# A change to a kernel

A Trainium2 kernel in raw Bass. Each change is traced through the code before it is run; then its result is given, and at the end why.

## The inputs

From the reference program:

~~~python
D_MODEL = 1024
BATCH = 1
SEQ = 1024
DEPTH = 2
GRID_W = 64
CTX_LEN = 256
NORM_EPS = 1e-6
ROPE_BASE = 10000.0
NEG_INF = -1e30
A_HEADS = 8
A_KV_HEADS = 2
A_HEAD_DIM = 64
A_WINDOW = 128
A_BLOCK = 128
B_HEADS = 4
B_HEAD_DIM = 128
B_CONV = 3
B_CHUNK = 64
C_HEADS = 16
C_NOPE = 64
C_ROPE = 32
C_V = 64
C_Q_RANK = 384
C_KV_RANK = 256
C_QBLOCK = 128
FFN_HIDDEN = ((8 * D_MODEL + 3 * 256 - 1) // (3 * 256)) * 256
A_Q_W = A_HEADS * A_HEAD_DIM
A_KV_W = A_KV_HEADS * A_HEAD_DIM
B_W = B_HEADS * B_HEAD_DIM
AB_SIZES = (A_Q_W, A_KV_W, A_KV_W, 3 * B_W, B_W, 2 * B_HEADS, 2 * B_HEADS)
AB_IN = sum(AB_SIZES)
AB_SPLITS = tuple(int(s) for s in np.cumsum(AB_SIZES)[:-1])
AB_OUT = A_Q_W + B_W
C_IN = C_Q_RANK + C_KV_RANK + C_ROPE
C_SPLITS = (C_Q_RANK, C_Q_RANK + C_KV_RANK)
C_OUT = C_HEADS * C_V
kernel_name = "hybrid_dit_swa_gdn_mla"
_drawn_inputs = setup_inputs
def setup_inputs(seed: int = 0) -> dict:
    key = jax.random.key(seed)
    ks = jax.random.split(key, 24)
    n_even = (DEPTH + 1) // 2
    n_odd = DEPTH // 2
    f32 = jnp.float32
    def nrm(k, shape, fan_in):
        return jax.random.normal(k, shape, f32) * fan_in ** -0.5
    dt = jnp.exp(jax.random.uniform(ks[13], (n_even, 2, B_HEADS), f32, np.log(1e-3), np.log(1e-1)))
    return {
        "x": jax.random.normal(ks[0], (BATCH, SEQ, D_MODEL), f32),
        "c": jax.random.normal(ks[1], (BATCH, D_MODEL), f32),
        "ctx": jax.random.normal(ks[2], (BATCH, CTX_LEN, D_MODEL), f32),
        "c_ctx": jax.random.normal(ks[3], (D_MODEL,), f32),
        "mod_w": nrm(ks[4], (DEPTH, D_MODEL, 6 * D_MODEL), D_MODEL),
        "mod_b": 0.02 * jax.random.normal(ks[5], (DEPTH, 6 * D_MODEL), f32),
        "norm_gains": 1.0 + 0.05 * jax.random.normal(ks[6], (DEPTH, 4, D_MODEL), f32),
        "ffn_w_gate": nrm(ks[7], (DEPTH, D_MODEL, FFN_HIDDEN), D_MODEL),
        "ffn_w_up": nrm(ks[8], (DEPTH, D_MODEL, FFN_HIDDEN), D_MODEL),
        "ffn_w_down": nrm(ks[9], (DEPTH, FFN_HIDDEN, D_MODEL), FFN_HIDDEN),
        "ab_w_in": nrm(ks[10], (n_even, D_MODEL, AB_IN), D_MODEL),
        "ab_sink": 0.5 * jax.random.normal(ks[11], (n_even, A_HEADS), f32),
        "ab_conv": nrm(ks[12], (n_even, B_CONV, 3 * B_W), B_CONV),
        "ab_a_log": jnp.log(jax.random.uniform(ks[14], (n_even, 2, B_HEADS), f32, 1.0, 16.0)),
        "ab_dt_bias": dt + jnp.log(-jnp.expm1(-dt)),
        "ab_out_norm": 1.0 + 0.05 * jax.random.normal(ks[15], (n_even, B_HEAD_DIM), f32),
        "ab_w_out": nrm(ks[16], (n_even, AB_OUT, D_MODEL), AB_OUT),
        "mla_w_in": nrm(ks[17], (n_odd, D_MODEL, C_IN), D_MODEL),
        "mla_q_norm": 1.0 + 0.05 * jax.random.normal(ks[18], (n_odd, C_Q_RANK), f32),
        "mla_kv_norm": 1.0 + 0.05 * jax.random.normal(ks[19], (n_odd, C_KV_RANK), f32),
        "mla_w_qb": nrm(ks[20], (n_odd, C_Q_RANK, C_HEADS * (C_NOPE + C_ROPE)), C_Q_RANK),
        "mla_w_kvb": nrm(ks[21], (n_odd, C_KV_RANK, C_HEADS * (C_NOPE + C_V)), C_KV_RANK),
        "mla_w_out": nrm(ks[22], (n_odd, C_OUT, D_MODEL), C_OUT),
    }
def setup_inputs(seed=0):
    import zlib
    import numpy as np
    out = dict(_drawn_inputs(seed))
    spreads = {}
    factors = {'ab_sink': 8.0, 'mla_q_norm': 8.0, 'mla_kv_norm': 2.751}
    for name, (base, spread) in spreads.items():
        noise = np.random.default_rng([zlib.crc32(name.encode()), seed]).standard_normal(out[name].shape)
        drawn = base * np.exp(spread * noise) if base else spread * noise
        out[name] = __import__('jax').numpy.asarray(drawn.astype(out[name].dtype))
    for name, factor in factors.items():
        out[name] = (out[name] * factor).astype(out[name].dtype)
    return out
~~~

## The kernel

This version passes the check below. Parts that the changes do not touch are left out, as marked.

~~~python
from contextlib import ExitStack
import numpy as np
import concourse.bass as bass
from concourse import mybir
ALU = mybir.AluOpType
ACT = mybir.ActivationFunctionType
F32 = mybir.dt.float32
AX_X = mybir.AxisListType.X
P = 128
D_MODEL, SEQ, CTX_LEN, DEPTH, GRID_W = 1024, 1024, 256, 2, 64
EPS = 1e-6
TOK = SEQ + CTX_LEN
KD = D_MODEL // P
NT, CT = TOK // P, CTX_LEN // P
LT = NT - CT
A_HEADS, A_KV, A_DIM = 8, 2, 64
B_HEADS, B_DIM = 4, 128
C_HEADS, C_NOPE, C_ROPE, C_V = 16, 64, 32, 64
C_QK = C_NOPE + C_ROPE
# ... lines 20 to 24 left out
ALL_CHUNKS = ((0, 512), (512, 512), (1024, 256))
LAT_CHUNKS = ((256, 512), (768, 512))
# ... lines 27 to 32 left out
def give(eng, sems, n=1):
    for s in sems:
        eng.sem_inc(s, n)
class Stage:
    used_semaphores = []
    def __init__(self, nc, name):
        self.nc, self.name, self.stack = nc, name, ExitStack()
# ... lines 40 to 49 left out
    def sb(self, name, *shape):
        return self.stack.enter_context(self.nc.sbuf_tensor(f"{self.name}_{name}", list(shape), F32))
    def ps(self, name, *shape):
        return self.stack.enter_context(self.nc.psum_tensor(f"{self.name}_{name}", list(shape), F32))
    def sem(self, name, n=None):
        sems = [self.nc.alloc_semaphore(f"{self.name}_{name}{i}") for i in range(n or 1)]
        Stage.used_semaphores += sems
        return sems if n else sems[0]
# ... lines 58 to 67 left out
        turned = [st.ps("turned_a", P, P), st.ps("turned_b", P, P)]
        loaded, cleared, transposed, columns = st.sem("loaded"), st.sem("cleared"), st.sem("transposed"), st.sem("columns")
# ... lines 70 to 107 left out
def adaln(nc, a, sb):
    NG, NS = 12, 3
# ... lines 110 to 113 left out
        w_in, w_free = st.sem("w_in", NS), st.sem("w_free", NS)
        out_full, out_free = st.sem("out_full", NS), st.sem("out_free", NS)
        mod_done, coef_step = st.sem("mod_done"), st.sem("coef_step")
        b_lo, _ = rows_at(ROWS_A, "mod_b")
        g_lo, _ = rows_at(ROWS_B, "norm_gains")
# ... lines 119 to 166 left out
def norms(nc, a, sb, name, segs, layer_y=None, y=None, layer_u=None, u=None):
# ... lines 168 to 170 left out
        stat = st.sb("stat", P, 2, 2, 4)
# ... lines 172 to 174 left out
        act_step, root, sub, eps_set = st.sem("act_step"), st.sem("root"), st.sem("sub"), st.sem("eps_set")
# ... lines 176 to 179 left out
            tmp = st.sb("tmp", P, D_MODEL)
# ... lines 181 to 313 left out
        w_in, w_free = st.sem("w_in", 2), st.sem("w_free", 2)
# ... lines 315 to 366 left out
        w_in, w_free = st.sem("w_in", 2), st.sem("w_free", 2)
        gate_full, up_full = st.sem("gate_full", nch), st.sem("up_full", nch)
        silu_full, pair_free = st.sem("silu_full", nch), st.sem("pair_free", nch)
        done = st.sem("done")
# ... lines 371 to 422 left out
        sums = st.ps("sums", P, 2, NT, nh)
        loaded, raw_full, step, act_step = st.sem("loaded"), st.sem("raw_full"), st.sem("step"), st.sem("act_step")
# ... lines 425 to 452 left out
                def done(ins, n=1):
                    ins.then_inc(step, 1)
                    dve.wait_ge(step, 1).then_inc(step, -1)
# ... lines 456 to 487 left out
                def done(ins):
                    ins.then_inc(act_step, 1)
                    act.wait_ge(act_step, 1).then_inc(act_step, -1)
# ... lines 491 to 502 left out
def conv_qkv(nc, a, sb, pb, qkv_dram):
    c_lo, _ = rows_at(ROWS_B, "conv")
    with Stage(nc, "conv") as st:
# ... lines 506 to 510 left out
        eps_set, step, act_step = st.sem("eps_set"), st.sem("step"), st.sem("act_step")
# ... lines 512 to 514 left out
        with nc.Block() as block:
# ... lines 516 to 542 left out
            def _(act):
                act.wait_ge(eps_set, 1)
                for b0, scale in groups:
                    with act.Fori(0, 2) as i:
                        for s in range(2):
                            act.wait_ge(y_full[s], 1).then_inc(y_full[s], -1)
                            ins = act.activation(z[s][:, :], y[s][:, :], ACT.Silu)
# ... lines 550 to 583 left out
def window_prepare(nc, a, sb, pa, k_dup, v_tok):
    with Stage(nc, "wprep") as st:
        names = ("swap", "dup0", "dup1", "dupswap0", "dupswap1")
        m = {n: st.sb(n, P, P) for n in names}
        cos, sin = st.sb("cos", P, TOK), st.sb("sin", P, TOK)
        tmp = [st.sb(f"tmp{i}", P, 512) for i in range(2)]
        rot = [st.ps(f"rot{j}", P, 512) for j in range(4)]
        vt = [st.ps(f"vt{j}", P, 512) for j in range(3)]
        loaded, full, free, step, v_full = st.sem("loaded"), st.sem("full", 4), st.sem("free", 4), st.sem("step"), st.sem("v_full")
# ... lines 593 to 618 left out
                def done(ins, n=1):
                    ins.then_inc(step, 1)
                    dve.wait_ge(step, 1).then_inc(step, -1)
# ... lines 622 to 649 left out
def window_attention(nc, a, sb, pa, k_dup, v_tok, x):
    W = 3 * P
    KEYS = CTX_LEN + W
    scale = float(A_DIM) ** -0.5
    with Stage(nc, "watt") as st:
# ... lines 655 to 660 left out
        stat = st.sb("stat", P, 2, 8)
        o_tok = [st.sb(f"o{s}", P, 4 * P) for s in range(2)]
        s_ps = [st.ps(f"sps{s}", P, 1024) for s in range(2)]
        t_ps = st.ps("tps", P, 1024)
        o_ps = [st.ps(f"ops{s}", P, 512) for s in range(2)]
        q_in, q_free = st.sem("q_in", 2), st.sem("q_free", 2)
        sink_in = st.sem("sink_in")
        s_full, s_free, s_scaled = st.sem("s_full", 2), st.sem("s_free", 2), st.sem("s_scaled", 2)
        p_full, pt_free, t_full, t_read, pt_full = st.sem("p_full", 2), st.sem("pt_free", 2), st.sem("t_full"), st.sem("t_read"), st.sem("pt_full", 2)
        o_full, o_free, sums = st.sem("o_full", 2), st.sem("o_free", 2), st.sem("sums", 2)
        step, act_step, neg_max, sexp_free, p_used = st.sem("step"), st.sem("act_step"), st.sem("neg_max", 2), st.sem("sexp_free", 2), st.sem("p_used", 2)
        o_done, ot_full, ot_free = st.sem("o_done", 2), st.sem("ot_full", 2), st.sem("ot_free", 2)
        C0 = 512 - CTX_LEN
        with nc.Block() as block:
# ... lines 675 to 685 left out
            def _(pe):
                def scores(s, h):
                    r, kv, lo = h % 2, h // (A_HEADS // A_KV), (h % 2) * A_DIM
                    pe.wait_ge(s_free[r], 1).then_inc(s_free[r], -1)
                    qh = q[s][lo:lo + A_DIM, h // 2, :]
                    pe.matmul(s_ps[r][:, C0:512], qh, k_dup[lo:lo + A_DIM, kv, P:P + CTX_LEN], start=True, stop=True)
                    pe.matmul(s_ps[r][:, 512:512 + W], qh, k[s][lo:lo + A_DIM, kv, :], start=True, stop=True).then_inc(s_full[r], 1)
                def values(s, h, t):
                    r, kv = h % 2, h // (A_HEADS // A_KV)
                    pe.wait_ge(p_full[r], 1).then_inc(p_full[r], -1)
                    pe.wait_ge(t_read, 1).then_inc(t_read, -1)
                    for j in range(KEYS // P):
                        mm = pe.transpose(t_ps[:, j * P:(j + 1) * P], s_sb[r][:, j * P:(j + 1) * P], sb["ident"][:, :])
                    mm.then_inc(t_full, 1)
                    pe.wait_ge(pt_full[r], 1).then_inc(pt_full[r], -1)
                    pe.wait_ge(o_free[r], 1).then_inc(o_free[r], -1)
                    for j in range(KEYS // P):
                        v = (v_tok[:, 1 + j, kv * A_DIM:(kv + 1) * A_DIM] if j < CT
                             else v_tok[:, bass.ds(t + (j - CT), 1), kv * A_DIM:(kv + 1) * A_DIM].rearrange("p o n -> p (o n)"))
                        mm = pe.matmul(o_ps[r][:, 0:A_DIM], p_t[r][:, j * P:(j + 1) * P], v, start=(j == 0), stop=(j == KEYS // P - 1))
                    mm.then_inc(o_full[r], 1)
# ... lines 707 to 721 left out
            def _(dve):
                def done(ins):
                    ins.then_inc(step, 1)
                    dve.wait_ge(step, 1).then_inc(step, -1)
# ... lines 726 to 745 left out
                def weighted(s, h):
                    r = h % 2
                    dve.wait_ge(t_full, 1).then_inc(t_full, -1)
                    dve.sem_inc(p_used[r], 1)
                    done(dve.tensor_copy(p_t[r][:, :], t_ps[:, 0:KEYS]))
                    dve.sem_inc(t_read, 1)
                    dve.sem_inc(pt_full[r], 1)
                    dve.wait_ge(sums[r], 1).then_inc(sums[r], -1)
                    done(dve.tensor_tensor(stat[:, r, 4:5], stat[:, r, 2:3], stat[:, r, 3:4], ALU.add))
                    done(dve.reciprocal(stat[:, r, 5:6], stat[:, r, 4:5]))
                    dve.wait_ge(o_full[r], 1).then_inc(o_full[r], -1)
                    done(dve.tensor_scalar(o_tok[s][:, h * A_DIM:(h + 1) * A_DIM], o_ps[r][:, 0:A_DIM], stat[:, r, 5:6], None, ALU.mult))
                    dve.sem_inc(o_free[r], 1)
# ... lines 759 to 772 left out
            def _(act):
                act.wait_ge(sink_in, 16)
                with act.Fori(0, NT // 2) as i:
                    for s in range(2):
                        for h in range(A_HEADS):
# ... lines 778 to 780 left out
                            act.activation(s_sb[r][:, :], s_sb[r][:, :], ACT.Exp, bias=stat[:, r, 1:2],
                                           accum_out=stat[:, r, 2:3]).then_inc(act_step, 1)
# ... lines 783 to 785 left out
def delta_rule(nc, a, sb, qkv_dram, cols, o_dirs):
    HP = [P, B_HEADS, P]
    with Stage(nc, "delta") as st:
# ... lines 789 to 795 left out
        E = lambda n: st.sem(n, 2)
        loaded = st.sem("loaded")
# ... lines 798 to 804 left out
        o_full, o_read, s_psum, s_full = E("o_full"), E("o_read"), E("s_psum"), E("s_full")
        step, act_step = st.sem("step"), st.sem("act_step")
# ... lines 807 to 816 left out
        with nc.Block() as block:
# ... lines 818 to 839 left out
                        pool.tensor_copy(t[d]["ld"][:, :, :], per_head(d, 0)).then_inc(ld_full[d], 1)
                over_chunks(pool, spread)
            @block.tensor
            def _(pe):
# ... lines 844 to 848 left out
                def chunk(s, tiles):
# ... lines 850 to 852 left out
                    ident = lambda h: sb["ident"][:, :]
# ... lines 854 to 899 left out
                def done(ins, *to):
                    ins.then_inc(step, 1)
                    dve.wait_ge(step, 1).then_inc(step, -1)
                    for x in to:
                        dve.sem_inc(x, 1)
# ... lines 905 to 971 left out
                        done(dve.tensor_tensor(x["vt"][:, :, :], bank[d][2][:, :, :], per_head(d, 4), ALU.mult), vn_full[d])
# ... lines 973 to 984 left out
                def done(ins, *to):
                    ins.then_inc(act_step, 1)
                    act.wait_ge(act_step, 1).then_inc(act_step, -1)
                    for x in to:
                        act.sem_inc(x, 1)
# ... lines 990 to 1007 left out
def head_norm(nc, a, sb, o_f, o_b, gate):
    g_lo, _ = rows_at(ROWS_A, "out_norm")
    with Stage(nc, "hnorm") as st:
# ... lines 1011 to 1014 left out
        eps_set, sum_full, sq_full, ss_full, rt_full, sg_full, step = (st.sem(n) for n in
            ("eps_set", "sum_full", "sq_full", "ss_full", "rt_full", "sg_full", "step"))
        act_step = st.sem("act_step")
# ... lines 1018 to 1055 left out
def latent_norms(nc, a, sb, c5, kpe, kpe_rot):
    q_lo, _ = rows_at(ROWS_A, "q_norm")
    with Stage(nc, "lnorm") as st:
# ... lines 1059 to 1061 left out
        cos, sin = st.sb("cos", P, TOK), st.sb("sin", P, TOK)
        tmp = [st.sb(f"tmp{i}", P, 512) for i in range(2)]
# ... lines 1064 to 1066 left out
        loaded, eps_set, sq_full, ss_full, act_step, rt_full, step, rot_full, rot_free = (st.sem(n) for n in
            ("loaded", "eps_set", "sq_full", "ss_full", "act_step", "rt_full", "step", "rot_full", "rot_free"))
        groups = ((range(0, 3), QR, LAT_CHUNKS), (range(3, 5), KVR, ALL_CHUNKS))
        rr = slice(C_NOPE, C_QK)
        with nc.Block() as block:
            @block.sync
            def _(sp):
                sp.dma_start(place[:, :], a["mats"][MATS.index("kpe_place")]).then_inc(loaded, 16)
                sp.dma_start(swap[:, :], a["mats"][MATS.index("kpe_swap")]).then_inc(loaded, 16)
                sp.dma_start(cos[:, :], a["rope_c"][0]).then_inc(loaded, 16)
                sp.dma_start(sin[:, :], a["rope_c"][1]).then_inc(loaded, 16)
            @block.scalar
            def _(act):
                act.wait_ge(eps_set, 1)
                for b in range(5):
                    lo = CTX_LEN if b < 3 else 0
                    act.activation(sq[b][:, lo:], c5[:, b, lo:], ACT.Square).then_inc(sq_full, 1)
                for g, (blocks, rank, chunks) in enumerate(groups):
                    for j, (t0, n) in enumerate(chunks):
                        act.wait_ge(ss_full, 1).then_inc(ss_full, -1)
                        act.activation(rt[:, g, t0:t0 + n], ss[g][j][:, 0:n], ACT.Sqrt, scale=1.0 / rank, bias=eps[:, :]).then_inc(rt_full, 1)
            @block.tensor
            def _(pe):
# ... lines 1090 to 1095 left out
                pe.wait_ge(loaded, 64)
                for j, (t0, n) in enumerate(ALL_CHUNKS):
                    pe.wait_ge(rot_free, 1).then_inc(rot_free, -1)
                    pe.matmul(rot[0][:, 0:n], place[0:C_ROPE, :], kpe[:, 0, t0:t0 + n], start=True, stop=True)
                    pe.matmul(rot[1][:, 0:n], swap[0:C_ROPE, :], kpe[:, 0, t0:t0 + n], start=True, stop=True).then_inc(rot_full, 1)
            @block.vector
            def _(dve):
                def done(ins, n=1):
                    ins.then_inc(step, 1)
                    dve.wait_ge(step, 1).then_inc(step, -1)
                dve.memset(eps[:, :], EPS).then_inc(eps_set, 1)
                dve.wait_ge(loaded, 64)
                give(dve, [rot_free])
                for g, (blocks, rank, chunks) in enumerate(groups):
                    dve.wait_ge(rt_full, len(chunks)).then_inc(rt_full, -len(chunks))
                    lo = chunks[0][0]
                    done(dve.reciprocal(rt[:, g, lo:], rt[:, g, lo:]))
                    for b in blocks:
                        dve.scalar_tensor_tensor(out=c5[:, b, lo:], in0=c5[:, b, lo:], scalar=sb["cols_a"][:, q_lo + b:q_lo + b + 1],
                                                 in1=rt[:, g, lo:], op0=ALU.mult, op1=ALU.mult)
                for j, (t0, n) in enumerate(ALL_CHUNKS):
                    dve.wait_ge(rot_full, 1).then_inc(rot_full, -1)
                    dve.tensor_tensor(tmp[0][rr, 0:n], rot[0][rr, 0:n], cos[rr, t0:t0 + n], ALU.mult).then_inc(step, 1)
                    dve.tensor_tensor(tmp[1][rr, 0:n], rot[1][rr, 0:n], sin[rr, t0:t0 + n], ALU.mult).then_inc(step, 1)
                    dve.wait_ge(step, 2).then_inc(step, -2)
                    dve.sem_inc(rot_free, 1)
                    done(dve.tensor_tensor(kpe_rot[rr, t0:t0 + n], tmp[0][rr, 0:n], tmp[1][rr, 0:n], ALU.add))
# ... lines 1123 to 1129 stand in the diff
        q_swap = st.sb("q_swap", P, P)
# ... lines 1131 to 1153 stand in the diff
                sp.dma_start(q_swap[:, :], a["mats"][MATS.index("q_swap")]).then_inc(loaded, 16)
                sp.dma_start(cos[:, :], a["rope_c"][0, :, CTX_LEN:]).then_inc(loaded, 16)
                sp.dma_start(sin[:, :], a["rope_c"][1, :, CTX_LEN:]).then_inc(loaded, 16)
                for s in range(2):
                    sp.dma_start(kt[s][rr, :], kpe_rot[rr, :]).then_inc(kpe_set, 16)
                wq_v = a["mla_w_qb"][0].rearrange("(k p) n -> p k n", p=P)
                wkv_v = a["mla_w_kvb"][0].rearrange("(k p) n -> p k n", p=P)
                with sp.Fori(0, C_HEADS // 2) as i:
                    for s in range(2):
                        sp.wait_ge(w_free[s], 1).then_inc(w_free[s], -1)
                        sp.dma_start(wq[s][:, :, :], wq_v[:, :, bass.ds((2 * i + s) * C_QK, C_QK)]).then_inc(w_in[s], 16)
                        sp.dma_start(wkv[s][:, :, :], wkv_v[:, :, bass.ds((2 * i + s) * (C_NOPE + C_V), C_NOPE + C_V)]).then_inc(w_in[s], 16)
# ... lines 1166 to 1301 stand in the diff
        def sbt(name, *shape):
            return ctx.enter_context(nc.sbuf_tensor(name, list(shape), F32))
        sb = {
            "ident": sbt("ident", P, P), "ones": sbt("ones", P, P),
            "cols_a": sbt("cols_a", P, P), "cols_b": sbt("cols_b", P, P),
            "silu_c": sbt("silu_c", P, KD, 2),
            "coef": sbt("coef", P, DEPTH, 2, 2, 3, KD),
        }
        h_ctx = nc.dram_tensor("h_ctx", (CTX_LEN, D_MODEL), F32, kind="Internal").ap()
        h_lat = nc.dram_tensor("h_lat", (SEQ, D_MODEL), F32, kind="Internal").ap()
        x, cx = a["x"][0], a["ctx"][0]
        u = sbt("u", P, KD, TOK)
        load_constants(nc, a, sb)
        adaln(nc, a, sb)
        norms(nc, a, sb, "norm_ab", [(1, 0, CT, cx, None), (0, CT, LT, x, None)], layer_u=(0, 0), u=u)
        x_mix = u
        qkv_dram = nc.dram_tensor("qkv_dram", (12, P, TOK), F32, kind="Internal").ap()
        cols = sbt("cols", P, NT, 2, 6, B_HEADS)
        with Stage(nc, "layer0") as l0:
            pa = l0.sb("pa", P, 10, TOK)
            decay_columns(nc, a, sb, u, cols)
            with Stage(nc, "layer0b") as l0b:
                pb = l0b.sb("pb", P, 12, TOK)
                w = a["ab_w_in"][0]
                project(nc, "in_ab", [(w, 0, P, 6, pa, 0), (w, 2304, P, 4, pa, 6), (w, 768, P, 12, pb, 0)], u, KD, ALL_CHUNKS)
                conv_qkv(nc, a, sb, pb, qkv_dram)
            with Stage(nc, "layer0c") as l0c:
                k_dup = l0c.sb("k_dup", P, A_KV, (NT + 2) * P)
                v_tok = l0c.sb("v_tok", P, NT + 2, P)
                window_prepare(nc, a, sb, pa, k_dup, v_tok)
                window_attention(nc, a, sb, pa, k_dup, v_tok, x_mix)
            Stage.recycle(nc)
            delta_rule(nc, a, sb, qkv_dram, cols, (x_mix[:, 4:8, :], pa[:, 0:4, :]))
            head_norm(nc, a, sb, x_mix[:, 4:8, :], pa[:, 0:4, :], pa[:, 6:10, :])
        Stage.recycle(nc)
        cond_tiles = ((1, 0, CT), (0, CT, LT))
        with Stage(nc, "out0") as st:
            y = st.sb("y", P, KD, TOK)
            project(nc, "out_ab", [(a["ab_w_out"][0], 0, P, KD, y, 0)], x_mix, KD, ALL_CHUNKS)
            norms(nc, a, sb, "res_ab", [(*cond_tiles[0], cx, h_ctx), (*cond_tiles[1], x, h_lat)],
                  layer_y=(0, 0), y=y, layer_u=(0, 1), u=u)
        def ffn(layer, chunks):
            with Stage(nc, f"hid{layer}") as f:
                hid = f.sb("hid", P, FB, TOK)
                ffn_hidden(nc, f"ffn{layer}", a["ffn_w_gate"][layer], a["ffn_w_up"][layer], u, hid, chunks)
                project(nc, f"down{layer}", [(a["ffn_w_down"][layer], 0, P, KD, u, 0)], hid, FB, chunks)
        ffn(0, ALL_CHUNKS)
        norms(nc, a, sb, "res_ffn0", [(*cond_tiles[0], h_ctx, None), (*cond_tiles[1], h_lat, h_lat)],
              layer_y=(0, 1), y=u, layer_u=(1, 0), u=u)
        Stage.recycle(nc)
        with Stage(nc, "layer1") as l1:
            c5, kpe, kpe_rot = l1.sb("c5", P, 5, TOK), l1.sb("kpe", C_ROPE, 1, TOK), l1.sb("kpe_rot", P, TOK)
            w = a["mla_w_in"][0]
            project(nc, "in_mla", [(w, 0, P, 5, c5, 0), (w, QR + KVR, C_ROPE, 1, kpe, 0)], u, KD, ALL_CHUNKS)
            latent_norms(nc, a, sb, c5, kpe, kpe_rot)
            latent_attention(nc, a, sb, c5, kpe_rot, u)
        with Stage(nc, "out1") as st:
            y = st.sb("y", P, KD, TOK)
            project(nc, "out_mla", [(a["mla_w_out"][0], 0, P, KD, y, 0)], u, KD, LAT_CHUNKS)
            Stage.recycle(nc)
            norms(nc, a, sb, "res_mla", [(*cond_tiles[1], h_lat, h_lat)], layer_y=(1, 0), y=y, layer_u=(1, 1), u=u)
        ffn(1, LAT_CHUNKS)
        norms(nc, a, sb, "res_ffn1", [(*cond_tiles[1], h_lat, out[0])], layer_y=(1, 1), y=u)
def tables():
    i = np.arange(P)
    eye = np.eye(P, dtype=np.float32)
    def pick(src, rows=P):
        m = np.zeros((P, P), np.float32)
        for out, s in enumerate(src):
            if s is not None:
                m[s, out] = 1.0
        return m
    half = A_DIM // 2
    mats = {"ident": eye, "ones": np.ones((P, P), np.float32)}
    swap = [(m // A_DIM) * A_DIM + (m % A_DIM + half) % A_DIM for m in i]
    mats["swap"] = pick(swap)
    for kv in range(2):
        mats[f"dup{kv}"] = pick([kv * A_DIM + m % A_DIM for m in i])
        mats[f"dupswap{kv}"] = pick([kv * A_DIM + (m % A_DIM + half) % A_DIM for m in i])
    hr = C_ROPE // 2
    mats["kpe_place"] = pick([m - C_NOPE if C_NOPE <= m < C_QK else None for m in i])
    mats["kpe_swap"] = pick([(m - C_NOPE + hr) % C_ROPE if C_NOPE <= m < C_QK else None for m in i])
# ... lines 1384 to 1392 left out
    def rope(dim):
# ... lines 1394 to 1399 left out
        sin = np.zeros((dim, TOK), np.float32)
# ... lines 1401 to 1408 left out
    for t in range(CT, NT):
        key = (t - CT) * P - P + np.arange(3 * P)
# ... lines 1411 to 1427 left out
~~~

## The check

Each version is built for the chip and then run in the instruction-level simulator with its race detector on. The run must end, and the outputs must be finite and agree with the reference within bounds. A version can fail by a data race, a semaphore race, a deadlock, NaN or inf, wrong values, a read of memory that it has not written, or a refusal by the build. The simulator fills memory that was never written with NaN and refuses most reads of bytes that still belong to an earlier tile.

## Change 1, to the kernel above

~~~diff
--- before.py
+++ after.py
@@ -1123,7 +1123,12 @@
 def latent_attention(nc, a, sb, c5, kpe_rot, x):
     scale = float(C_QK) ** -0.5
     NQ = LT
+    AUG = C_QK + 1
     rr = slice(C_NOPE, C_QK)
+    row = slice(C_QK, AUG)
+    F32R = mybir.dt.float32r
+    units = [(kt, half) for kt in range(NT) for half in range(2)]
+    NS, NPT, LAG = 3, 4, 2
     with Stage(nc, "latt") as st:
         wq = [st.sb(f"wq{s}", P, 3, C_QK) for s in range(2)]
         wkv = [st.sb(f"wkv{s}", P, 2, C_NOPE + C_V) for s in range(2)]
@@ -1131,23 +1136,40 @@
         cos, sin = st.sb("cos", P, SEQ), st.sb("sin", P, SEQ)
         kt = [st.sb(f"kt{s}", P, TOK) for s in range(2)]
         qt = [st.sb(f"qt{s}", P, SEQ) for s in range(2)]
-        vt = [st.sb(f"vt{s}", P, NT, C_V) for s in range(2)]
-        prob = [st.sb(f"prob{s}", P, TOK) for s in range(2)]
-        prob_t = [st.sb(f"prob_t{s}", P, TOK) for s in range(2)]
+        kt_r = st.stack.enter_context(nc.sbuf_tensor("latt_kt_r", [P, TOK], F32R))
+        qt_r = st.stack.enter_context(nc.sbuf_tensor("latt_qt_r", [P, SEQ], F32R))
+        vt = [st.sb(f"vt{s}", P, NT, C_V + 1) for s in range(2)]
+        prob = [st.sb(f"prob{r}", P, 512) for r in range(NPT)]
         tmp = st.sb("tmp", P, 512)
         o_tok = st.sb("o_tok", P, NQ, 2 * C_V)
-        stat = st.sb("stat", P, 2, 8)
-        s_ps = [st.ps(f"s{r}", P, 1536) for r in range(2)]
-        t_ps = st.ps("t", P, 512)
-        o_ps = st.ps("o", P, 512)
+        part_max = st.sb("part_max", P, NQ, 3)
+        neg_max = st.sb("neg_max", P, NQ)
+        rec = st.sb("rec", P, 2, 4)
+        s_ps = [st.ps(f"s{r}", P, 512) for r in range(NS)]
+        m_ps = [st.ps(f"m{r}", P, 512) for r in range(2)]
+        pj_ps = st.ps("pj", P, 512)
+        o_ps = [st.ps(f"o{half}", P, 4, P) for half in range(2)]
         w_in, w_free = st.sem("w_in", 2), st.sem("w_free", 2)
-        loaded, kpe_set = st.sem("loaded"), st.sem("kpe_set")
-        q_proj, q_copied, rot_full, kv_proj, proj_read = st.sem("q_proj"), st.sem("q_copied"), st.sem("rot_full"), st.sem("kv_proj"), st.sem("proj_read")
-        head_ready = st.sem("head_ready", 2)
-        s_full, s_free, neg_max, p_full, p_free, sums = (st.sem(n, 2) for n in ("s_full", "s_free", "neg_max", "p_full", "p_free", "sums"))
-        t_full, t_free, pt_full, pt_free, o_full, o_free = st.sem("t_full"), st.sem("t_free"), st.sem("pt_full"), st.sem("pt_free", 2), st.sem("o_full"), st.sem("o_free")
-        step, act_step, turn_ready, turned = st.sem("step"), st.sem("act_step"), st.sem("turn_ready"), st.sem("turned")
-        GR = ((0, 4), (4, 4), (8, 2))
+        loaded, kpe_set, ones_set, kpe_read = st.sem("loaded"), st.sem("kpe_set"), st.sem("ones_set"), st.sem("kpe_read")
+        pj_full, pj_free, q_copied = st.sem("pj_full"), st.sem("pj_free"), st.sem("q_copied")
+        r_ready, m_full, m_free, neg_ready, head_ready = st.sem("r_ready"), st.sem("m_full", 2), st.sem("m_free", 2), st.sem("neg_ready"), st.sem("head_ready")
+        rounded = st.sem("rounded")
+        s_full, s_free = st.sem("s_full", NS), st.sem("s_free", NS)
+        p_full, p_free = st.sem("p_full", NPT), st.sem("p_free", NPT)
+        o_full, o_free, step, act_step = st.sem("o_full"), st.sem("o_free"), st.sem("step"), st.sem("act_step")
+        head_used = st.sem("head_used", 2)
+        q_fixed, k_copied = st.sem("q_fixed"), st.sem("k_copied")
+        n_units = len(units)
+        def over_heads(eng, prepare, main):
+            for piece in prepare(0, 0):
+                piece()
+            with eng.Fori(0, C_HEADS // 2 - 1) as i:
+                main(0, prepare(1, 2 * i + 1))
+                main(1, prepare(0, 2 * i + 2))
+                main.pair(i)
+            main(0, prepare(1, C_HEADS - 1))
+            main(1, [])
+            main.pair(C_HEADS // 2 - 1)
         with nc.Block() as block:
             @block.sync
             def _(sp):
@@ -1166,136 +1188,198 @@
             @block.tensor
             def _(pe):
                 pe.wait_ge(loaded, 48)
-                pe.wait_ge(kpe_set, 32)
-                def project_head(s):
-                    pe.wait_ge(w_in[s], 32).then_inc(w_in[s], -32)
-                    pe.wait_ge(s_free[0], 1).then_inc(s_free[0], -1)
-                    pe.wait_ge(s_free[1], 1).then_inc(s_free[1], -1)
-                    for j, (t0, n) in enumerate(LAT_CHUNKS):
+                pe.wait_ge(ones_set, 1)
+                def prepare(s, h):
+                    def query(j):
+                        t0, n = LAT_CHUNKS[j]
+                        if j == 0:
+                            pe.wait_ge(w_in[s], 32).then_inc(w_in[s], -32)
+                        pe.wait_ge(pj_free, 1).then_inc(pj_free, -1)
                         for k in range(3):
-                            mm = pe.matmul(s_ps[0][0:C_QK, j * 512:j * 512 + n], wq[s][:, k, :], c5[:, k, t0:t0 + n], start=(k == 0), stop=(k == 2))
-                    mm.then_inc(q_proj, 1)
-                    for j, (t0, n) in enumerate(ALL_CHUNKS):
+                            mm = pe.matmul(pj_ps[0:C_QK, 0:n], wq[s][:, k, :], c5[:, k, t0:t0 + n], start=(k == 0), stop=(k == 2))
+                        mm.then_inc(pj_full, 1)
+                    def rotate(j):
+                        pe.wait_ge(q_copied, 1).then_inc(q_copied, -1)
+                        pe.wait_ge(pj_free, 1).then_inc(pj_free, -1)
+                        pe.matmul(pj_ps[:, :], q_swap[0:C_QK, :], qt[s][0:C_QK, j * 512:(j + 1) * 512], start=True, stop=True).then_inc(pj_full, 1)
+                    def key(j):
+                        t0, n = ALL_CHUNKS[j]
+                        pe.wait_ge(pj_free, 1).then_inc(pj_free, -1)
                         for k in range(2):
-                            mm = pe.matmul(s_ps[1][0:C_NOPE, t0:t0 + n], wkv[s][:, k, 0:C_NOPE], c5[:, 3 + k, t0:t0 + n], start=(k == 0), stop=(k == 1))
-                    mm.then_inc(kv_proj, 1)
-                    pe.wait_ge(q_copied, 1).then_inc(q_copied, -1)
-                    for j, (t0, n) in enumerate(LAT_CHUNKS):
-                        mm = pe.matmul(s_ps[0][:, j * 512:j * 512 + n], q_swap[0:C_QK, :], qt[s][0:C_QK, j * 512:j * 512 + n], start=True, stop=True)
-                    mm.then_inc(rot_full, 1)
-                    pe.wait_ge(proj_read, 1).then_inc(proj_read, -1)
-                    for t in range(NT):
-                        for k in range(2):
-                            mm = pe.matmul(s_ps[1][:, t * C_V:(t + 1) * C_V], c5[:, 3 + k, t * P:(t + 1) * P], wkv[s][:, k, C_NOPE:], start=(k == 0), stop=(k == 1))
-                    mm.then_inc(kv_proj, 1)
-                def scores(s, qb):
-                    r = qb % 2
+                            mm = pe.matmul(pj_ps[0:C_NOPE, 0:n], wkv[s][:, k, 0:C_NOPE], c5[:, 3 + k, t0:t0 + n], start=(k == 0), stop=(k == 1))
+                        mm.then_inc(pj_full, 1)
+                    def value(t0, t1):
+                        pe.wait_ge(pj_free, 1).then_inc(pj_free, -1)
+                        for t in range(t0, t1):
+                            for k in range(2):
+                                mm = pe.matmul(pj_ps[:, (t - t0) * C_V:(t - t0 + 1) * C_V], c5[:, 3 + k, t * P:(t + 1) * P], wkv[s][:, k, C_NOPE:], start=(k == 0), stop=(k == 1))
+                        mm.then_inc(pj_full, 1)
+                    def maxima(qb, j):
+                        if qb == 0 and j == 0:
+                            pe.wait_ge(r_ready, 1).then_inc(r_ready, -1)
+                        t0, n = ALL_CHUNKS[j]
+                        r = (3 * qb + j) % 2
+                        pe.wait_ge(m_free[r], 1).then_inc(m_free[r], -1)
+                        pe.matmul(m_ps[r][:, 0:n], qt_r[0:C_QK, qb * P:(qb + 1) * P], kt_r[0:C_QK, t0:t0 + n], start=True, stop=True).then_inc(m_full[r], 1)
+                    def negated(j):
+                        if j == 0:
+                            pe.wait_ge(neg_ready, 1).then_inc(neg_ready, -1)
+                        pe.wait_ge(pj_free, 1).then_inc(pj_free, -1)
+                        for q in range(4):
+                            mm = pe.matmul(pj_ps[C_QK:AUG, q * P:(q + 1) * P], neg_max[:, 4 * j + q:4 * j + q + 1], sb["ident"][:, :], start=True, stop=True)
+                        mm.then_inc(pj_full, 1)
+                    return ([lambda j=j: query(j) for j in range(2)] + [lambda: key(0), lambda: rotate(0), lambda: key(1), lambda: rotate(1), lambda: key(2)]
+                            + [lambda: value(0, 8), lambda: value(8, NT)] + [lambda: None] * 4
+                            + [lambda q=q, j=j: maxima(q, j) for q in range(NQ) for j in range(3)]
+                            + [lambda j=j: negated(j) for j in range(2)])
+                def scores(s, n):
+                    t, half = units[n]
+                    r = n % NS
                     pe.wait_ge(s_free[r], 1).then_inc(s_free[r], -1)
-                    for j, (t0, n) in enumerate(ALL_CHUNKS):
-                        mm = pe.matmul(s_ps[r][:, t0:t0 + n], qt[s][0:C_QK, qb * P:(qb + 1) * P], kt[s][0:C_QK, t0:t0 + n], start=True, stop=True)
-                    mm.then_inc(s_full[r], 1)
-                def values(s, qb):
-                    r = qb % 2
+                    pe.matmul(s_ps[r][:, :], kt[s][0:AUG, t * P:(t + 1) * P], qt[s][0:AUG, half * 512:(half + 1) * 512], start=True, stop=True).then_inc(s_full[r], 1)
+                def values(s, n):
+                    t, half = units[n]
+                    r = n % NPT
+                    if n == 0:
+                        pe.wait_ge(o_free, 1).then_inc(o_free, -1)
                     pe.wait_ge(p_full[r], 1).then_inc(p_full[r], -1)
-                    for g, (t0, n) in enumerate(GR):
-                        pe.wait_ge(t_free, 1).then_inc(t_free, -1)
-                        for t in range(t0, t0 + n):
-                            mm = pe.transpose(t_ps[:, (t - t0) * P:(t - t0 + 1) * P], prob[r][:, t * P:(t + 1) * P], sb["ident"][:, :])
-                        mm.then_inc(t_full, 1)
-                    pe.wait_ge(o_free, 1).then_inc(o_free, -1)
-                    pe.wait_ge(pt_full, 1).then_inc(pt_full, -1)
-                    for t in range(NT):
-                        mm = pe.matmul(o_ps[:, 0:C_V], prob_t[r][:, t * P:(t + 1) * P], vt[s][:, t, :], start=(t == 0), stop=(t == NT - 1))
-                    mm.then_inc(o_full, 1)
-                with pe.Fori(0, C_HEADS // 2) as i:
-                    for s in range(2):
-                        project_head(s)
-                        pe.wait_ge(head_ready[s], 1).then_inc(head_ready[s], -1)
-                        scores(s, 0)
-                        for qb in range(NQ):
-                            if qb + 1 < NQ:
-                                scores(s, qb + 1)
-                            values(s, qb)
-                    pe.wait_ge(turn_ready, 1).then_inc(turn_ready, -1)
-                    for b in range(NQ // 4):
-                        pe.wait_ge(t_free, 1).then_inc(t_free, -1)
+                    for q in range(4):
+                        mm = pe.matmul(o_ps[half][:, q, 0:C_V + 1], prob[r][:, q * P:(q + 1) * P], vt[s][:, t, :],
+                                       start=(t == 0 and q == 0), stop=(t == NT - 1), skip_group_check=True)
+                    mm.then_inc(p_free[r], 1)
+                def main(s, pieces):
+                    pieces = list(pieces)
+                    pe.wait_ge(head_ready, 1).then_inc(head_ready, -1)
+                    for n in range(n_units + LAG):
+                        if n < n_units:
+                            scores(s, n)
+                        if n < n_units and pieces:
+                            pieces.pop(0)()
+                        if n >= LAG:
+                            values(s, n - LAG)
+                        if n < n_units and pieces:
+                            pieces.pop(0)()
+                    assert not pieces
+                    pe.drain().then_inc(o_full, 1)
+                def pair(i):
+                    pe.wait_ge(head_used[0], 1).then_inc(head_used[0], -1)
+                    for j in range(2):
+                        pe.wait_ge(pj_free, 1).then_inc(pj_free, -1)
                         for q in range(4):
-                            mm = pe.transpose(t_ps[:, q * P:(q + 1) * P], o_tok[:, 4 * b + q, :], sb["ident"][:, :])
-                        mm.then_inc(turned, 1)
+                            mm = pe.transpose(pj_ps[:, q * P:(q + 1) * P], o_tok[:, 4 * j + q, :], sb["ident"][:, :])
+                        mm.then_inc(pj_full, 1)
+                main.pair = pair
+                over_heads(pe, prepare, main)
             @block.vector
             def _(dve):
-                def done(ins):
+                def done(ins, *to):
                     ins.then_inc(step, 1)
                     dve.wait_ge(step, 1).then_inc(step, -1)
+                    for x_ in to:
+                        dve.sem_inc(x_, 1)
                 dve.wait_ge(loaded, 48)
-                for g in (w_free, s_free, p_free):
+                dve.wait_ge(kpe_set, 32)
+                for g in (w_free, m_free):
                     give(dve, g)
-                give(dve, [t_free, o_free])
-                def head(s):
-                    dve.wait_ge(q_proj, 1).then_inc(q_proj, -1)
-                    done(dve.tensor_copy(qt[s][0:C_QK, :], s_ps[0][0:C_QK, 0:SEQ]))
-                    dve.sem_inc(q_copied, 1)
-                    dve.wait_ge(kv_proj, 1).then_inc(kv_proj, -1)
-                    done(dve.tensor_copy(kt[s][0:C_NOPE, :], s_ps[1][0:C_NOPE, 0:TOK]))
-                    dve.sem_inc(proj_read, 1)
-                    dve.wait_ge(rot_full, 1).then_inc(rot_full, -1)
-                    for j in range(2):
+                give(dve, [pj_free, o_free])
+                for s in range(2):
+                    dve.memset(kt[s][row, :], 1.0).then_inc(step, 1)
+                    dve.memset(vt[s][:, :, C_V:], 1.0).then_inc(step, 1)
+                dve.tensor_copy(kt_r[rr, :], kt[0][rr, :]).then_inc(step, 1)
+                dve.wait_ge(step, 5).then_inc(step, -5)
+                dve.sem_inc(ones_set, 1)
+                def prepare(s, h):
+                    def query(j):
+                        dve.wait_ge(pj_full, 1).then_inc(pj_full, -1)
+                        done(dve.tensor_copy(qt[s][0:C_QK, j * 512:(j + 1) * 512], pj_ps[0:C_QK, :]), pj_free, q_copied)
+                    def rotate(j):
                         c = slice(j * 512, (j + 1) * 512)
-                        done(dve.tensor_tensor(tmp[rr, :], s_ps[0][rr, c], sin[rr, c], ALU.mult))
+                        dve.wait_ge(pj_full, 1).then_inc(pj_full, -1)
+                        done(dve.tensor_tensor(tmp[rr, :], pj_ps[rr, :], sin[rr, c], ALU.mult), pj_free)
                         done(dve.tensor_tensor(qt[s][rr, c], qt[s][rr, c], cos[rr, c], ALU.mult))
                         done(dve.tensor_tensor(qt[s][rr, c], qt[s][rr, c], tmp[rr, :], ALU.add))
-                    dve.wait_ge(kv_proj, 1).then_inc(kv_proj, -1)
-                    dve.sem_inc(w_free[s], 1)
-                    done(dve.tensor_copy(vt[s][:, :, :], s_ps[1][:, 0:NT * C_V].rearrange("p (t d) -> p t d", d=C_V)))
-                    dve.sem_inc(s_free[0], 1)
-                    dve.sem_inc(s_free[1], 1)
-                    dve.sem_inc(head_ready[s], 1)
-                def maximum(qb):
-                    r = qb % 2
-                    dve.wait_ge(s_full[r], 1).then_inc(s_full[r], -1)
-                    done(dve.tensor_reduce(stat[:, r, 0:1], s_ps[r][:, 0:TOK], AX_X, ALU.max))
-                    done(dve.tensor_scalar(stat[:, r, 1:2], stat[:, r, 0:1], -scale, None, ALU.mult))
-                    dve.sem_inc(neg_max[r], 1)
-                def weighted(s, qb):
-                    r = qb % 2
-                    for g, (t0, n) in enumerate(GR):
-                        dve.wait_ge(t_full, 1).then_inc(t_full, -1)
-                        done(dve.tensor_copy(prob_t[r][:, t0 * P:(t0 + n) * P], t_ps[:, 0:n * P]))
-                        dve.sem_inc(t_free, 1)
-                    dve.sem_inc(p_free[r], 1)
-                    dve.sem_inc(pt_full, 1)
-                    dve.wait_ge(sums[r], 1).then_inc(sums[r], -1)
-                    done(dve.reciprocal(stat[:, r, 5:6], stat[:, r, 4:5]))
+                        if j == 1:
+                            dve.sem_inc(q_fixed, 1)
+                    def key(j):
+                        t0, n = ALL_CHUNKS[j]
+                        dve.wait_ge(pj_full, 1).then_inc(pj_full, -1)
+                        done(dve.tensor_copy(kt[s][0:C_NOPE, t0:t0 + n], pj_ps[0:C_NOPE, 0:n]), pj_free)
+                        if j == 2:
+                            dve.sem_inc(k_copied, 1)
+                    def value(t0, t1):
+                        dve.wait_ge(pj_full, 1).then_inc(pj_full, -1)
+                        if t1 == NT:
+                            dve.sem_inc(w_free[s], 1)
+                        done(dve.tensor_copy(vt[s][:, t0:t1, 0:C_V], pj_ps[:, 0:(t1 - t0) * C_V].rearrange("p (t d) -> p t d", d=C_V)), pj_free)
+                    def maxima(qb, j):
+                        t0, n = ALL_CHUNKS[j]
+                        r = (3 * qb + j) % 2
+                        dve.wait_ge(m_full[r], 1).then_inc(m_full[r], -1)
+                        done(dve.tensor_reduce(part_max[:, qb, j:j + 1], m_ps[r][:, 0:n], AX_X, ALU.max), m_free[r])
+                        if qb == NQ - 1 and j == 2:
+                            done(dve.tensor_reduce(neg_max[:, :], part_max[:, :, :], AX_X, ALU.max))
+                            done(dve.tensor_scalar(neg_max[:, :], neg_max[:, :], -1.0, None, ALU.mult), neg_ready)
+                    def negated(j):
+                        dve.wait_ge(pj_full, 1).then_inc(pj_full, -1)
+                        done(dve.tensor_copy(qt[s][row, j * 512:(j + 1) * 512], pj_ps[row, :]), pj_free)
+                        if j == 1:
+                            dve.sem_inc(head_ready, 1)
+                    return ([lambda j=j: query(j) for j in range(2)] + [lambda: key(0), lambda: rotate(0), lambda: key(1), lambda: rotate(1), lambda: key(2)]
+                            + [lambda: value(0, 8), lambda: value(8, NT)] + [lambda: None] * 4
+                            + [lambda q=q, j=j: maxima(q, j) for q in range(NQ) for j in range(3)]
+                            + [lambda j=j: negated(j) for j in range(2)])
+                def main(s, pieces):
+                    for piece in pieces:
+                        piece()
                     dve.wait_ge(o_full, 1).then_inc(o_full, -1)
-                    done(dve.tensor_scalar(o_tok[:, qb, s * C_V:(s + 1) * C_V], o_ps[:, 0:C_V], stat[:, r, 5:6], None, ALU.mult))
+                    for half in range(2):
+                        done(dve.reciprocal(rec[:, half, :], o_ps[half][:, :, C_V]))
+                        done(dve.tensor_tensor(o_tok[:, 4 * half:4 * half + 4, s * C_V:(s + 1) * C_V], o_ps[half][:, :, 0:C_V],
+                                               rec[:, half, :].rearrange("p (q o) -> p q o", o=1).to_broadcast([P, 4, C_V]), ALU.mult))
                     dve.sem_inc(o_free, 1)
-                with dve.Fori(0, C_HEADS // 2) as i:
-                    for s in range(2):
-                        head(s)
-                        maximum(0)
-                        for qb in range(NQ):
-                            if qb + 1 < NQ:
-                                maximum(qb + 1)
-                            weighted(s, qb)
-                    dve.sem_inc(turn_ready, 1)
-                    for b in range(NQ // 4):
-                        dve.wait_ge(turned, 1).then_inc(turned, -1)
-                        done(dve.tensor_copy(x[:, bass.ds(i, 1), CTX_LEN + b * 512:CTX_LEN + (b + 1) * 512], t_ps[:, :].rearrange("p (o n) -> p o n", o=1)))
-                        dve.sem_inc(t_free, 1)
+                    if s == 1:
+                        dve.sem_inc(head_used[0], 1)
+                def pair(i):
+                    for j in range(2):
+                        dve.wait_ge(pj_full, 1).then_inc(pj_full, -1)
+                        done(dve.tensor_copy(x[:, bass.ds(i, 1), CTX_LEN + j * 512:CTX_LEN + (j + 1) * 512], pj_ps[:, :].rearrange("p (o n) -> p o n", o=1)), pj_free)
+                main.pair = pair
+                over_heads(dve, prepare, main)
             @block.scalar
             def _(act):
-                with act.Fori(0, C_HEADS // 2) as i:
-                    for s in range(2):
-                        for qb in range(NQ):
-                            r = qb % 2
-                            act.wait_ge(neg_max[r], 1).then_inc(neg_max[r], -1)
-                            act.wait_ge(p_free[r], 1).then_inc(p_free[r], -1)
-                            act.activation(prob[r][:, :], s_ps[r][:, 0:TOK], ACT.Exp, scale=scale, bias=stat[:, r, 1:2],
-                                           accum_out=stat[:, r, 4:5]).then_inc(act_step, 1)
-                            act.wait_ge(act_step, 1).then_inc(act_step, -1)
-                            act.sem_inc(s_free[r], 1)
-                            act.sem_inc(p_full[r], 1)
-                            act.sem_inc(sums[r], 1)
+                give(act, s_free)
+                def prepare(s, h):
+                    def round_query(j):
+                        c = slice(j * 512, (j + 1) * 512)
+                        if j == 0:
+                            act.wait_ge(q_fixed, 1).then_inc(q_fixed, -1)
+                        act.activation(qt_r[0:C_QK, c], qt[s][0:C_QK, c], ACT.Copy).then_inc(rounded, 1)
+                    def round_key(j):
+                        t0, n = ALL_CHUNKS[j]
+                        if j == 0:
+                            act.wait_ge(k_copied, 1).then_inc(k_copied, -1)
+                        act.activation(kt_r[0:C_NOPE, t0:t0 + n], kt[s][0:C_NOPE, t0:t0 + n], ACT.Copy).then_inc(rounded, 1)
+                        if j == 2:
+                            act.wait_ge(rounded, 5).then_inc(rounded, -5)
+                            act.sem_inc(r_ready, 1)
+                    return [lambda j=j: round_query(j) for j in range(2)] + [lambda j=j: round_key(j) for j in range(3)]
+                def main(s, pieces):
+                    pieces = list(pieces)
+                    for n in range(n_units):
+                        r, b = n % NS, n % NPT
+                        act.wait_ge(s_full[r], 1).then_inc(s_full[r], -1)
+                        act.wait_ge(p_free[b], 1).then_inc(p_free[b], -1)
+                        act.activation(prob[b][:, :], s_ps[r][:, :], ACT.Exp, scale=scale).then_inc(act_step, 1)
+                        act.wait_ge(act_step, 1).then_inc(act_step, -1)
+                        act.sem_inc(s_free[r], 1)
+                        act.sem_inc(p_full[b], 1)
+                        for _ in range(2 if n >= 3 else 0):
+                            if pieces:
+                                pieces.pop(0)()
+                main.pair = lambda i: None
+                for r in range(NPT):
+                    act.sem_inc(p_free[r], 1)
+                over_heads(act, prepare, main)
 def program(nc, a, out):
     Stage.used_semaphores = []
     with ExitStack() as ctx:
~~~

### Trace

1. Hunk by hunk, in order.
   - Hunk 1 adds `AUG`=97, `row`=slice(96,97), `F32R`, `units` (10 key tiles × 2 query halves = 20), and `NS, NPT, LAG = 3, 4, 2`.
   - Hunk 2, SBUF: adds `kt_r`, `qt_r` (float32r), `part_max`, `neg_max` and `rec`. `vt` grows to 65 columns, `prob` becomes four tiles of 512, and `prob_t` and `stat` go.
   - Hunk 2, PSUM: `s_ps`×3, `m_ps`×2, `pj_ps`, `o_ps`×2. The semaphore set is new, and `over_heads` is added.
   - Hunk 3, PE: `prepare` pieces are interleaved with transposed scores and values, then a drain and `pair`. DVE: the matching pieces, then normalisation. ACT: rounding copies and an Exp without bias.

2. Space. PSUM is 3+2+1+2 = 8 banks, since `[P,4,P]` fp32 is 2048 bytes. SBUF per partition loses 20480 (`prob`, `prob_t`) and gains 8192 (`prob`) + 5120 + 4096 (`kt_r`, `qt_r`) + 80 (`vt`) plus about 100, so it shrinks. The stage goes from 36 to 41 semaphores. The recycling body is left out.

3. Algebra. `scores` contracts 97 rows: `kt` row 96 is 1.0 and `qt` row 96 is the negated raw maximum. The result is s−max with keys on partitions, and `scale=scale` inside Exp gives exp(scale·(s−max)). `prob[r][:, q*P:(q+1)*P]` is keys × queries and is already a valid stationary operand. `vt` column 64 is 1.0, so output column 64 is the row sum. Does a rounded maximum harm the result? It shifts all keys of a query alike, and the division by column 64 removes it. The shift is a small fraction of the score, so Exp cannot overflow. This closes.

4. Row 96. `negated` multiplies `neg_max[:, c:c+1]` (128×1) by the identity into `pj_ps[96:97, q*P:(q+1)*P]`. Output start 96 with one column is a legal column tile by the Trainium skill's TensorE page (0/32/64/96). DVE copies partition 96 to partition 96. Columns 4j+q map to query tiles 4j+q, matching `qt` columns j*512+q*128.

5. First writes before reads.
   - `kt[s]` rows 64:96 come from the `kpe_set` DMAs, and DVE waits for 32.
   - Row 96 and `vt[..., C_V:]` are memset, and `kt_r[rr]` is copied. Those are 2+2+1 = 5 increments against `wait_ge(step, 5)`, then `ones_set`, for which PE waits.
   - `kt_r` rows 0:64 and `qt_r` rows 0:96 come from ACT: 2+3 = 5 increments of `rounded`, a wait for 5, then `r_ready`. PE waits for that before `maxima(0,0)`.
   - `qt` rows 0:96 come from `query`, and row 96 from `negated` before `head_ready`. No unwritten row is read.

6. Accumulation in `o_ps`. For t=0, q=0 `start` is true and for q=1..3 it is false. By the Trainium skill's PSUM page, the start clears bits over the whole 2 KiB bank on every written quadrant. Slices q=1..3 therefore find clear bits and overwrite, and t≥1 adds. Four groups with four starts would have wiped each other's bits, but only one start exists per bank. Halves 0 and 1 are separate banks. Columns 0:65 of each 128 stay disjoint. `skip_group_check=True` covers the unusual flags. This closes.

7. Piece count on PE: 2+5+2+4+24+2 = 39. `main` offers two slots in each of 20 trips, which is 40, so `assert not pieces` holds. DVE builds the same order with the same four empty lambdas.

8. Deadlock: can ACT block PE? PE index 5 (`rotate(1)`) falls in trip 2 and index 6 (`key(2)`) in trip 3.
   - ACT reaches `q_fixed` after unit 3. PE issues `scores(3)` in trip 3 using `s_free[0]` from unit 0, after `rotate(1)`, so `q_fixed` arrives.
   - ACT after unit 4 waits for `k_copied`, which needs only trip 3. The fifth rounding piece comes after unit 5 and gives `r_ready`.
   - PE waits for it at index 13, the second slot of trip 6. It has already issued `scores(6)` (`s_free[0]` from unit 3) and needed `p_full` of unit 4 before that slot. ACT reaches unit 5 without needing trip 6.
   - At unit 4 `p_free[0]` needs `values(0)`, done in trip 2. No cycle appears here.

9. Head boundaries. PE trip 2 waits for `o_free`, which DVE gives after reading the previous `o_ps`, before any piece of its next `prepare`. PE pieces 0 to 3 of the next head may wait for DVE, and DVE waits only for the earlier `o_full`, already raised by the drain. Pair: PE waits for `head_used[0]`, raised once when s==1. Both engines then take two `pj` turns. This closes without a cycle. `maxima` uses 24 turns per head, an even number, so the parity of `(3 * qb + j) % 2` restarts at bank 0, twelve each.

10. Reuse of `qt[s]`, `kt[s]`, `vt[s]`. While `main(0)` reads set 0, DVE writes set 1. The last readers of set 1 were in the previous `main(1)`, after which DVE waited for `o_full`. Is `pe.drain().then_inc(o_full, 1)` a completion signal? The PSUM page says that an increment on a drain instruction is one, unlike a nop. The last values matmul also raises `p_free`, so the drain carries the second signal. Both score and value reads are covered.

11. Reuse of `qt_r`, `kt_r`. ACT overwrites them for the next head after `q_fixed` and `k_copied`. DVE raises both only after taking all 24 `m_full` of the previous head, and each of those is on the reading matmul. ACT's reads of `qt[s]` and `kt[s]` precede `r_ready`, which DVE's later writes reach through `m_full`. `negated` writes row 96 only, outside the rows ACT read. This closes.

12. Semaphore shape. `q_copied` can reach 2 before `rotate(0)`. Both increments are DVE's, in order, and PE has also passed the `pj_free` of both queries by `key(0)`, and that of `key(0)` itself before `rotate(0)`. No foreign increment can meet the wait. `p_free` starts with ACT's own increment; PE adds only after the matching `p_full`. `s_free` comes from ACT alone. `w_free[s]` rises after `pj_full` of `value(8, NT)`, the last weight reader; SP's 16 waits match 16 heads.

13. `neg_max`, `o_tok`, `prob`. DVE rewrites `neg_max` after taking both `negated` `pj_full` counts. `o_tok` is rewritten after both pair turns were taken. ACT rewrites `prob[b]` after `p_free[b]` from the last of four in-order matmuls. `rec` is waited through `step` before its use as a broadcast operand.

14. Operand legality. Both `maxima` operands are float32r and filled by instructions writing float32r tiles, output fp32, N ≤ 512. The Trainium skill does not say more on rounding rules for float32r. DVE starts are 0, 64 and 96. `tensor_tensor` from `o_ps` has one PSUM input, `rec` being in SBUF. The reduce of `[P,8,3]` over X gives `[P,8]`. No illegal operand is seen.

15. Weighing. No fault was met. The riskiest new access is DVE's read of `o_ps` and the later overwrite of `qt`, `kt`, `vt`, closed by `pe.drain().then_inc(o_full, 1)`. The next is the single-start accumulation in `o_ps`, closed by `start=(t == 0 and q == 0)`. The remaining doubt lies with float32r rules and the detector's view of the drain. The forecast is a pass.

Verdict before the run: it passes the check (chance of passing: 84 in 100).

### Result

The version passed the check.

## Why change 1 passed

A near version deadlocked:

~~~text
DeadlockException: Deadlock detected!
simulate(): machine quiescent with 5 timeline(s) still parked — deadlock:
  Core 0: PE waits for ACT, ACT waits for PE.
  The program has branches, so an instruction said to be still to come may never run.
  Core 0: PE is stuck at I-8421 (EventSemaphore, just before kernel.py:1223): latt_r_ready0 (Sem137) is 0 and must be >= 1. ACT I-10065 (EventSemaphore, just before kernel.py:1372) would add 1, but comes 15 instructions after I-10050, where ACT is stuck; 2 more instructions would add to it.
[cut]
~~~

From that version to this one (the hunks that bear on the fault; 6 others are left out):

~~~diff
--- before.py
+++ after.py
@@ -1374,11 +1374,12 @@
                         act.sem_inc(s_free[r], 1)
                         act.sem_inc(p_full[b], 1)
-                        if n >= 4 and pieces:
-                            pieces.pop(0)()
+                        for _ in range(2 if n >= 3 else 0):
+                            if pieces:
+                                pieces.pop(0)()
                 main.pair = lambda i: None
                 for r in range(NPT):
                     act.sem_inc(p_free[r], 1)
                 over_heads(act, prepare, main)
-def program(nc, a, out, stop=None, dump=None):
+def program(nc, a, out):
     Stage.used_semaphores = []
     with ExitStack() as ctx:
~~~

The riskiest place is where ACT raises `r_ready` inside `main`. PE has two piece slots per trip, so piece 13, `maxima(0,0)`, falls in the second slot of trip 6. By then PE has issued scores only up to unit 6. ACT must therefore raise `r_ready` without needing unit 7.

`for _ in range(2 if n >= 3 else 0):` runs the five rounding pieces as two after unit 3, two after unit 4 and one after unit 5. From PE, unit 5 needs `scores(5)` and, for `p_free[1]`, `values(1)` of trip 3, so `r_ready` arrives in time.

The near version had `if n >= 4 and pieces:`, one piece per unit, after units 4 to 8. PE stood at `r_ready` after `scores(6)`, while ACT needed `scores(7)` and `scores(8)`. The message agrees: PE waits for `latt_r_ready0` at 0, and the increment comes 15 instructions after ACT's stop. Counting from the `s_full` wait of unit 7 to `act.sem_inc(r_ready, 1)` after unit 8 gives exactly 15. The two further increments fit a stop in the first `main` of the loop (likely).

The deciding rule comes from the code: each engine's waits stand in its own program order.

On a chip. No chip run of this version is shown, and a pass in the simulator leaves that open.

The trace in hindsight. The forecast was right. Step 8 decided it: piece 13 in trip 6, the fifth rounding piece after unit 5.
Step 9 is false in "PE pieces 0 to 3 of the next head may wait for DVE": trip 2 pops piece 4, `key(1)`, before the `o_free` wait, so it is pieces 0 to 4. Its conclusion stands.
Step 12 is false in "that of `key(0)` itself before `rotate(0)`": that release is taken inside `rotate(0)`, after its `q_copied` wait.
Step 3's "small fraction of the score" was a guess. The run settles it for these inputs, and settles the float32r build rules and the detector's view of the drain. Step 15 ranked `o_ps` above the `r_ready` handshake, where the near version failed.

To carry over. Where engines interleave preparation pieces with a bounded pipeline, number the slot of each wait and of its increment, and check that the increment needs no unit which the waiting engine issues only after that wait.
